# A change to a kernel

A Trainium2 kernel in raw Bass. Each change is traced through the code before it is run; then its result is given, and at the end why.

## The inputs

From the reference program:

~~~python
D_MODEL = 1024
BATCH = 1
SEQ = 512
DEPTH = 1
N_Q_HEADS = 8
N_KV_HEADS = 2
GROUP = N_Q_HEADS // N_KV_HEADS
HEAD_DIM = 64
ROT_DIM = HEAD_DIM // 4
ROPE_THETA = 500000.0
WINDOW = 128
ATTN_BLOCK = 128
ATTN_WIDTH = N_Q_HEADS * HEAD_DIM
KV_WIDTH = N_KV_HEADS * HEAD_DIM
HGRN_HEADS = 4
HGRN_KEY_DIM = 128
HGRN_VAL_DIM = 128
HGRN_KEY_WIDTH = HGRN_HEADS * HGRN_KEY_DIM
HGRN_WIDTH = HGRN_HEADS * HGRN_VAL_DIM
HGRN_CHUNK = 64
IN_SIZES = (ATTN_WIDTH, KV_WIDTH, KV_WIDTH,
            HGRN_KEY_WIDTH, HGRN_KEY_WIDTH, HGRN_WIDTH, HGRN_WIDTH,
            D_MODEL, D_MODEL)
IN_WIDTH = sum(IN_SIZES)
N_GROUPS = 4
EXPERTS_PER_GROUP = 8
N_EXPERTS = N_GROUPS * EXPERTS_PER_GROUP
TOP_K = 2
EXPERT_FF = 512
MOE_BLOCK = 128
NORM_EPS = 1e-6
CHUNK = 64
N_LEFT_CHUNKS = 8
BAND = (N_LEFT_CHUNKS + 1) * CHUNK
D_MIX = D_MODEL
D_ATTN = D_MIX // 2
N_HEADS = D_ATTN // HEAD_DIM
D_POOL = D_MIX - D_ATTN
POOL_WINDOWS = (2, 4, 8, 16)
N_POOL_GROUPS = len(POOL_WINDOWS)
def setup_inputs(seed=0):
    out = dict(first_inputs(seed))
    for name, value in second_inputs(seed + 1).items():
        if name != "x":
            out[name + "_2"] = value
    return out
def setup_inputs(seed=0):
    import zlib
    import numpy as np
    out = dict(_drawn_inputs(seed))
    spreads = {}
    factors = {'q_norm_w': 4.597,
     'k_norm_w': 7.335,
     'attn_sinks': 63.709,
     'hgrn_norm_w': 2.784,
     'b_router_group': 3.224,
     'q_norm_2': 7.971,
     'k_norm_2': 7.968}
    for name, (base, spread) in spreads.items():
        noise = np.random.default_rng([zlib.crc32(name.encode()), seed]).standard_normal(out[name].shape)
        drawn = base * np.exp(spread * noise) if base else spread * noise
        out[name] = __import__('jax').numpy.asarray(drawn.astype(out[name].dtype))
    for name, factor in factors.items():
        out[name] = (out[name] * factor).astype(out[name].dtype)
    return out
~~~

## The kernel

This version passes the check below. Parts that the changes do not touch are left out, as marked.

~~~python
from contextlib import ExitStack
import concourse.bass as bass
from concourse import mybir
ALU = mybir.AluOpType
ACT = mybir.ActivationFunctionType
AX = mybir.AxisListType
F32 = mybir.dt.float32
F32R = mybir.dt.float32r
I32 = mybir.dt.int32
U32 = mybir.dt.uint32
T, D, NB = 512, 1024, 4
EPS = 1e-6
WIN = 64
NE = 32
NP = NE // 2
GP = 4
FF = 512
# ... lines 18 to 30 left out
        self.sem, self.by, self.n, self.at, self.known = sem, by, 0, {}, False
# ... lines 32 to 34 left out
        assert self.known or key not in self.at, key
        self.at[key] = self.n
# ... lines 37 to 39 left out
class Port:
    def __init__(self, e):
        self.e, self.past = e, {}
    def wait_ge(self, sig, key):
        v = sig.value(key)
        if self.past.get(id(sig), 0) < v:
            self.past[id(sig)] = v
            self.e.wait_ge(sig.sem, v)
# ... lines 48 to 53 left out
class Banks:
    def __init__(self):
        self.held = [False] * 8
        self.at = 0
        self.lo, self.hi = 0, 8
    def span(self, lo, hi):
        self.lo, self.hi, self.at = lo, hi, lo
    def take(self, n=1):
        for _ in range(16):
            b = self.at
            if b % n == 0 and b + n <= self.hi and not any(self.held[b:b + n]):
                break
            self.at = self.at + 1 if self.at + 1 < self.hi else self.lo
        else:
            raise ValueError("no bank is free")
        self.at = b + n if b + n < self.hi else self.lo
# ... lines 70 to 78 left out
class Unit:
    def __init__(self, key, src, kc, n):
        self.key, self.src, self.kc, self.n = key, src, kc, n
        self.raw = self.hi = self.lo = self.slot = self.done = None
        self.raw_free, self.hl_free = [], []
        self.cut = kc * n
class Feed:
# ... lines 86 to 89 left out
    def split_hi(self):
        self.steps.append(("hi", self.first + self.split))
        self.rounded = True
    def split_lo(self):
        self.steps.append(("lo", self.first + self.split))
# ... lines 95 to 109 left out
        self.taken += 1
        return self.first + u
def units(key, w, k0, k1, c0, c1):
    out = []
    for k in range(k0, k1, 4):
        e = min(k + 4, k1)
        out.append(Unit(key, w[k * 128:e * 128, c0:c1].rearrange("(k p) n -> p k n", p=128), e - k, c1 - c0))
    return out
# ... lines 118 to 132 stand in the diff
    plan = []
    for half in range(2):
        o = half * 1408
        for i, (a, b) in enumerate(FCUTS):
            plan.extend(units((pre, "g", half, i), I[pre + "_w_gate_2"][0], 0, 8, o + a, o + b))
            plan.extend(units((pre, "u", half, i), I[pre + "_w_up_2"][0], 0, 8, o + a, o + b))
        for c in range(2):
            plan.extend(units((pre, "d", half, c), I[pre + "_w_down_2"][0], half * 11, half * 11 + 11,
                              c * 512, c * 512 + 512))
    return plan
INP = [("qa", 0, 512), ("kv", 512, 768), ("qh", 768, 1280), ("gh", 2304, 2816), ("fh", 1280, 1792), ("ih", 1792, 2304),
       ("za0", 2816, 3328), ("za1", 3328, 3840), ("zb0", 3840, 4352), ("zb1", 4352, 4864)]
ZS = ("za0", "za1", "zb0", "zb1")
def make_plan(I):
    p1 = []
    for n, a, b in INP:
        p1.extend(units((n,), I["w_in"][0], 0, 8, a, b))
    for c in range(2):
        p1.extend(units(("ba", c), I["w_branch_attn"][0], 0, 4, c * 512, c * 512 + 512))
        p1.extend(units(("bh", c), I["w_branch_hgrn"][0], 0, 4, c * 512, c * 512 + 512))
    for c in range(2):
        p1.extend(units(("wo", c), I["w_out"][0], 0, 8, c * 512, c * 512 + 512))
    p2 = make_plan_moe(I)
    p3 = make_plan_ffn(I, "ffn1")
    for c in (0, 1, 3, 2):
        p3.extend(units(("in2", c), I["w_in_2"][0], 0, 8, c * 512, c * 512 + 512))
    p4 = []
    for c in range(2):
        p4.extend(units(("wo2",), I["w_out_2"][0], 0, 8, c * 512, c * 512 + 512))
    return p1, p2, p3, p4, make_plan_ffn(I, "ffn2")
def interleave(main, side):
    def go():
        while main and next(main[0], 0) == 0:
            main.pop(0)
# ... lines 167 to 169 left out
    while main:
# ... lines 171 to 187 left out
def norm_order(S, feed, name, order):
    for tb in order:
# ... lines 190 to 192 left out
def schedule_mixer1(S, p1):
# ... lines 194 to 299 left out
    main = [dense_steps(S, feed, (n,), 2, 4) for n, _, _ in INP[2:]] + [branch_a()]
    feed.spread = True
    interleave(main, chain(attention(), hgrn()))
    feed.spread = False
    S.append(("r_load",))
    for c in range(2):
# ... lines 306 to 308 left out
        dense(S, feed, ("bh", c), 1, 4)
# ... lines 310 to 312 left out
def schedule_moe(S, loop):
# ... lines 314 to 318 left out
    if loop:
# ... lines 320 to 322 left out
    def product(kind, i):
        b = banks.take()
        for h in range(2):
            S.append(("gu", kind, i, h, b))
# ... lines 327 to 344 left out
    for i in range(NP):
        g, more = i // GP, i // GP + 1 < NP // GP
        if i and i % GP == 0 and more:
# ... lines 348 to 353 left out
        else:
            for q in range(GP):
# ... lines 356 to 363 left out
    combine(NP - 1)
def next_group(i, g, more, one, slots):
    if more:
        for c in range(2):
            one("cols", g + 1, 2 * (i % GP) + c)
        slots(GP * (g + 1) + i % GP)
def schedule_ffn(S, feed, pre, order):
    norm_order(S, feed, pre, order)
    for half in range(2):
        for gi, (a, b) in enumerate(FCUTS):
# ... lines 374 to 377 left out
def schedule_mixer2(S, feed, p4, first4):
# ... lines 379 to 385 left out
    main = [dense_steps(S, feed, ("in2", c), 2, 4) for c in (1, 3, 2)]
# ... lines 387 to 410 left out
    def side():
# ... lines 412 to 443 left out
        main.append(wo_steps(3))
        yield 1
        for n in range(4, 10):
# ... lines 447 to 451 left out
            if n % 2:
                main.append(wo_steps(3 - (n - 2) // 2))
# ... lines 454 to 457 left out
    interleave(main, side())
def program(nc, I, out):
# ... lines 460 to 462 left out
    KB = 1024
    ring = base
    arena = base + 64 * KB
    def at(name, off, shape, dt=F32):
        n = 4
        for s in shape[1:]:
            n *= s
        o = arena + int(off * KB)
        assert o % 32 == 0 and o + n <= end, (name, off, n, end - arena)
        return nc.alloc_sbuf_tensor_at(name, shape, dt, offset=o)
    with ctx:
        sigs = []
        def sig(name, by=1):
            s = Sig(ctx.enter_context(nc.semaphore(name)), by)
            sigs.append(s)
            return s
        PS = ctx.enter_context(nc.psum_tensor("PS", [128, 8, 512], F32))
        raw = [nc.alloc_sbuf_tensor_at(f"raw{i}", [128, 2048], F32, offset=ring + i * 8 * KB) for i in range(4)]
        hi = [nc.alloc_sbuf_tensor_at(f"hi{i}", [128, 2048], F32R, offset=ring + (4 + i) * 8 * KB) for i in range(2)]
# ... lines 482 to 490 stand in the diff
        SM = at("SM", 19.25, [128, 176])
        def cst(n):
            o, w = CW[n]
            return C1[:, o:o + w]
        def bc(a, axis, shape):
            return a.unsqueeze(axis).broadcast_to(shape)
        ident, ones = cst("ident"), cst("ones")
# ... lines 498 to 512 left out
        xs1 = at("xs", 64, [128, NB, D])
# ... lines 514 to 520 left out
        pTb = [at("pTb0", 84, [128, 2, 4, 128]), nc.alloc_sbuf_tensor_at("pTb1", [128, 2, 4, 128], F32, offset=spare)]
        attnT = at("attnT", 132, [128, 4, T])
        stg = [at("stg0", 140, [128, 512]), nc.alloc_sbuf_tensor_at("stg1", [128, 512], F32, offset=spare + 4 * KB)]
        sq = at("sq", 116, [128, 2, 640])
        ANG, KF, CS, SN = (at(n, 128 + 0.125 * i, [128, 4, 8]) for i, n in enumerate(("ANG", "KF", "CSt", "SNt")))
# ... lines 526 to 542 left out
        St = at("St", 120, [128, 128])
        QB = at("QB", 120.5, [128, T])
        KN = at("KN", 122.5, [128, 3, 128])
        TK = nc.alloc_sbuf_tensor_at("TK", [128, T], F32, offset=spare)
        hss = at("hss", 31.5, [128, 16])
        eb = at("eb", 31.5625, [128, 4])
        hTh, hTl = at("hTh", 64, [128, 4, T], F32R), at("hTl", 72, [128, 4, T], F32R)
        aTh, aTl = at("aTh", 96, [128, 4, T], F32R), at("aTl", 80, [128, 4, T], F32R)
# ... lines 551 to 574 stand in the diff
            ro[0] += n
            assert ro[0] <= 1600
            return RT[:, o:o + n]
        lg, le = Lg[:, :, 0:4], Lg[:, :, 4:36].rearrange("p b (g j) -> p b g j", g=4)
        gm, gtop, m1, top1, m2, top2, gsum, e2, den = (rt(4) for _ in range(9))
        g1h, dlg = (rt(16).rearrange("p (b n) -> p b n", b=4) for _ in range(2))
        lsel, o1, l2, o2 = (rt(32).rearrange("p (b j) -> p b j", b=4) for _ in range(4))
        ls, *OO = (rt(128).rearrange("p (b g j) -> p b g j", b=4, g=4) for _ in range(3))
# ... lines 583 to 585 left out
        FNB = at("FNB", 128, [128, D])
        xs_f = {"ffn1": at("xs_ffn1", 32, [128, NB, D]), "ffn2": at("xs_ffn2", 112.5, [128, NB, D])}
# ... lines 588 to 590 left out
        xs2 = at("xs2", 32, [128, NB, D])
        xh2, xl2 = at("xh2", 48, [128, 8, T], F32R), at("xl2", 64, [128, 8, T], F32R)
        qn, kn, v2 = (at(n, 80 + 8 * i, [128, NB, 512]) for i, n in enumerate(("qn2", "kn2", "v2")))
# ... lines 594 to 596 left out
        P2 = [[at(f"P2{i}{k}", o, [128, 4, 128]) for k, o in enumerate(os)]
              for i, os in enumerate(((136.5, 138.5, 140.5, 24), (26, 28, 30, 92.25)))]
        Bt = at("Bt", 32, [128, 8, 256])
        QW = at("QW", 21, [128, 2, 64])
        QS2 = at("QS2", 21.5, [128, 64])
        S4 = at("S4", 21.75, [128, 32])
        PW = at("PW", 22, [128, 4, 128])
        pTh, pTl = at("pTh", 48, [128, 4, T], F32R), at("pTl", 56, [128, 4, T], F32R)
        a2h, a2l = at("a2h", 64, [128, 4, T], F32R), at("a2l", 72, [128, 4, T], F32R)
        W0 = [at(f"PP{i}", 80 + 2.0625 * i, [128, 16 + T]) for i in range(2)]
        dd = [at(f"dd{i}", 84.25 + 2 * i, [128, T]) for i in range(4)]
# ... lines 608 to 614 stand in the diff
        p_norm, a_norm, v_norm = sig("p_turned"), sig("a_norm"), sig("v_norm")
        a_hi, v_lo, g_lo = sig("a_rounded"), sig("v_rest"), sig("g_rest")
        p_mm, a_ev, v_ev = sig("p_product"), sig("a_evicted"), sig("v_evicted")
        p_at, a_at, v_at = sig("p_attn"), sig("a_attn"), sig("v_attn")
        p_hg, a_hg, v_hg, g_hg = sig("p_hgrn"), sig("a_hgrn"), sig("v_hgrn"), sig("g_hgrn")
        p_rt, a_rt, v_rt, g_rt = sig("p_route"), sig("a_route"), sig("v_route"), sig("g_route")
        p_m2, a_m2, v_m2, g_m2 = sig("p_mix2"), sig("a_mix2"), sig("v_mix2"), sig("g_mix2")
# ... lines 622 to 628 stand in the diff
        first_moe, first3 = len(p1), len(p1) + len(p2)
        first4 = first3 + len(p3)
        first5 = first4 + len(p4)
        def split_events(u):
            if U[u].cut < U[u].kc * U[u].n:
                return [(a_hi, u), (v_lo, u), (g_lo, u)]
            return [(a_hi, u), (v_lo, u)]
        def place(first, n, raws, his, los, at_raw, at_hl):
            for j in range(n):
                u = U[first + j]
                r, h = j % len(raws), j % len(his)
                u.raw, u.hi, u.lo = raws[r], his[h], los[h]
                u.raw_free = at_raw[r] if j < len(raws) else split_events(first + j - len(raws))
                u.hl_free = at_hl[h] if j < len(his) else [U[first + j - len(his)].done]
        for group, first, n in ((p1, 0, len(p1)), (p2, first_moe, len(p2)), (p3, first3, len(p3)), (p5, first5, len(p5))):
            for j in range(n):
                key = group[j].key
                ui = sum(1 for q in group[:j] if q.key == key)
                if group is not p2:
                    nbk = 4 if key[0][:3] != "ffn" or key[1] == "d" else (FCUTS[key[3]][1] - FCUTS[key[3]][0]) // 128
                    group[j].done = (p_mm, (key, ui, nbk - 1))
        main, again = Moe("", False), Moe("l_", True)
        for u in p2:
            u.done = (main.p, u.key)
        for u in p4:
            u.cut = 1024
        for j, u in enumerate(p4):
            u.done = (p_m2, ("wo2", 0, j // 2, j % 2))
        def ends(first, n, k, f):
            return [f(max(u for u in range(first, first + n) if (u - first) % k == i)) for i in range(k)]
        place(0, len(p1), raw[0:3], hi, lo, [[]] * 3, [[]] * 2)
# ... lines 660 to 680 stand in the diff
        before.extend(norm_before_moe)
        before.extend((("hn_turn",), ("logits",), ("hn_split",)))
        schedule_moe(experts, False)
        schedule_moe(experts_again, True)
        feed3 = Feed(after, p3, first3, 2)
        schedule_ffn(after, feed3, "ffn1", (0, 1, 2, 3))
        schedule_mixer2(after, feed3, p4, first4)
# ... lines 688 to 690 left out
        NORMS = {
# ... lines 692 to 696 left out
        def x_ready(port, name, tb):
            if name == "n1":
                port.wait_ge(d_x[tb], 0)
            elif name == "hn":
                port.wait_ge(v_ev, (("wo", 1), tb))
            elif name == "ffn1":
                port.wait_ge(main.v, ("x", NP - 1, tb, 1))
            elif name == "ffn2":
                port.wait_ge(v_m2, ("x", tb, 1))
            else:
                port.wait_ge(v_ev, (("ffn1" if name == "n2" else "ffn2", "d", 1, 1), tb))
# ... lines 708 to 710 left out
        def operand(key):
            n = key[0]
            if n in ("ba", "bh"):
                xh, xl = (aTh, aTl) if n == "ba" else (hTh, hTl)
                def ready(port, k):
                    port.wait_ge(a_hg, ("aT" if n == "ba" else "hTh", k))
                    port.wait_ge(v_hg, ("aTl" if n == "ba" else "hTl", k))
                return xh, xl, False, ready
            if n == "wo":
                def ready(port, k):
                    port.wait_ge(v_ev, ("mT", k))
# ... lines 722 to 724 left out
            if n in ("ffn1", "ffn2"):
                if key[1] == "d":
                    def ready(port, k):
                        port.wait_ge(v_ev, ("h", n, key[2], k))
# ... lines 729 to 738 left out
        def sp_program(sp):
            e = sp.e
            e.dma_start(C1[:, 0:128], I["c_f32"][:, 0:128]).then_inc(*d_first(0))
            e.dma_start(SM[:, 0:68], I["c_par"]).then_inc(*d_first(1))
            for tb in range(NB):
                e.dma_start(x_sb[:, tb, :], I["x"][0, tb * 128:tb * 128 + 128, :]).then_inc(*d_x[tb](0))
            def load(u, w):
                q = U[u]
                dst = q.raw[:, 0:q.kc * q.n].rearrange("p (k n) -> p k n", k=q.kc)
                e.dma_start(dst, q.src).then_inc(*w[q.slot](u))
            for u in range(3):
                load(u, d_w)
            e.dma_start(C1[:, 128:NC1], I["c_f32"][:, 128:NC1]).then_inc(*d_const(0))
            e.dma_start(M1[:, :], I["c_m1"]).then_inc(*d_const(1))
            e.dma_start(MK[:, :], I["c_mask"]).then_inc(*d_const(2))
            e.dma_start(POS[:, :], I["positions"]).then_inc(*d_const(3))
            e.dma_start(WQK[:, :, :].rearrange("p h d -> p (h d)"),
                        I["qk_norm"].partition_broadcast(128)[:, 0, :]).then_inc(*d_const(4))
            e.dma_start(HNW[:, :], I["hgrn_norm_w"].partition_broadcast(128)[:, 0, :]).then_inc(*d_const(5))
# ... lines 758 to 764 stand in the diff
                    sp.wait_ge(s, k)
                load(u, d_w)
            sp.wait_ge(v_ev, (("ffn2", "d", 1, 1), 3))
            e.dma_start(FNB[:, :], I["final_norm_2"].partition_broadcast(128)[:, 0, :]).then_inc(*d_late(0))
            for tb in range(NB):
                sp.wait_ge(v_norm, ("final", "x", tb))
                e.dma_start(out[0, tb * 128:tb * 128 + 128, :], ot[:, tb, :]).then_inc(*d_out(tb))
            sp.wait_ge(d_out, NB - 1)
            sp.wait_ge(d_z[0], 14)
            sp.wait_ge(d_z[1], 15)
        def sp_again(sp):
# ... lines 776 to 783 stand in the diff
            def rest(u):
                q = U[u]
                if q.cut == q.kc * q.n:
                    return
                c, w = q.cut, q.kc * q.n
                pool.wait_ge(a_hi, u)
                pool.e.tensor_tensor(q.lo[:, c:w], q.raw[:, c:w], q.hi[:, c:w].bitcast(F32), ALU.subtract).then_inc(*g_lo(u))
            return rest
        def pool_program(pool):
# ... lines 793 to 805 left out
            def r_load():
                pool.wait_ge(v_hg, ("hTl", 3))
                e.dma_start(n2b[:, :], I["norm2_w"].partition_broadcast(128)[:, 0, :]).then_inc(*d_r(0))
                e.dma_start(WR[:, :, :], I["w_router"]).then_inc(*d_r(1))
                e.dma_start(BR[:, :], I["b_router"].partition_broadcast(128)[:, 0, :]).then_inc(*d_r(2))
            def hg_scaled(h, lv, p):
                i = 8 * h + lv
                pool.wait_ge(a_hg, ("dec", h, lv))
                pool.wait_ge(v_hg, ("kk", h))
# ... lines 815 to 836 left out
                                    hn[:, tb, :].rearrange("t (p k) -> t k p", k=8),
                                    hnh[:, tb, :].bitcast(F32).rearrange("t (k p) -> t k p", k=8),
                                    ALU.subtract).then_inc(*g_rt(("hnl", tb)))
            todo = {"z_load": z_load, "r_load": r_load, "hg_scaled": hg_scaled, "hg_tail2": hg_tail2, "hg_tail3": hg_tail3,
                    "hg_var": hg_var, "hn_split": hn_split, "lo": rest}
            for name, *a in before + experts:
                if name in todo:
# ... lines 844 to 850 stand in the diff
            def m2_bias():
                pool.wait_ge(v_norm, ("n2", "l", 7))
                e.dma_start(Bt[:, :, :], I["rel_tile"]).then_inc(*d_bt(0))
                pool.wait_ge(d_bt, 0)
                e.tensor_tensor(Bt[:, :, 128:256], Bt[:, :, 128:256], bc(cst("cmask"), 1, [128, 8, 128]),
                                ALU.add).then_inc(*g_m2("bias"))
                pool.wait_ge(v_ev, (("ffn1", "d", 1, 1), 3))
# ... lines 858 to 865 left out
            def m2_pool():
                pool.wait_ge(a_m2, ("T", 1, 3))
                for q, w in enumerate(W0):
# ... lines 869 to 891 left out
            todo = {"m2_load": m2_load, "m2_bias": m2_bias, "m2_norm": m2_norm, "m2_pool": m2_pool, "lo": rest}
# ... lines 893 to 897 left out
        def pe_moe(pe, m, freed, todo):
# ... lines 899 to 902 left out
            def cols(g, c, b):
                pe.wait_ge(m.v, ("S", g))
                if not m.loop:
# ... lines 906 to 915 left out
            def slots_(i, b1, b2):
                q = 2 * (i % GP)
# ... lines 918 to 920 left out
                    x = e.transpose(PS[:, b1, tb * 128:tb * 128 + 128], sv[tb], ident)
                x.then_inc(*m.p(("ST", i)))
                freed[b1] = [(m.a, ("ST", i))]
                if not m.loop:
                    pe.wait_ge(v_rt, "we")
                taken(b2)
                for tb in range(NB):
# ... lines 928 to 935 stand in the diff
            def gu(kind, i, h, b):
# ... lines 937 to 950 stand in the diff
                taken(b)
                for j in range(4):
                    x = e.transpose(PS[:, b, j * 128:j * 128 + 128], HF[:, j, :], ident)
                x.then_inc(*m.p(("HT", i)))
                freed[b] = [(m.a, ("HT", i))]
            def down(i, b):
# ... lines 957 to 971 stand in the diff
                taken(b)
                pe.wait_ge(m.v, ("YL", i, c))
                pe.wait_ge(m.a, ("ST", i))
                e.matmul(PS[:, b, :], ST[i % 6][:, tb, :], YH[:, c, :], start=True, stop=False)
                e.matmul(PS[:, b, :], ST[i % 6][:, tb, :], YL[:, c, :], start=False,
                         stop=True).then_inc(*m.p(("back", i, tb, c)))
                freed[b] = [(m.v, ("x", i, tb, c))]
            todo.update({"cols": cols, "slots": slots_, "gu": gu, "turn_h": turn_h, "down": down, "combine": combine})
        def pe_program(pe):
# ... lines 981 to 985 left out
            def turn(name):
                xs, _, _, _, order = NORMS[name]
                for tb in order:
                    for c in range(8):
                        pe.wait_ge(d_first, 1)
                        pe.wait_ge(v_norm, (name, "x", tb))
                        if tb == order[0]:
                            taken(c)
                        x = e.transpose(PS[:, c, tb * 128:tb * 128 + 128], xs[:, tb, c * 128:c * 128 + 128], ident)
                        if tb == order[3]:
                            x.then_inc(*p_norm((name, c)))
                            freed[c] = [(v_norm, (name, "l", c))]
            def mm(key, ui, i, u):
                q = U[u]
# ... lines 1000 to 1005 left out
                h, l = (x[:, 0:q.kc * q.n].rearrange("p (k n) -> p k n", k=q.kc) for x in (q.hi, q.lo))
                o = PS[:, i, 0:q.n if still else 512]
                k0 = 4 * ui
                final = u + 1 == len(U) or U[u + 1].key != key
                for kk in range(q.kc):
                    k = k0 + kk
                    s0, s1 = k == 0, final and kk == q.kc - 1
                    ready(pe, k)
                    c = slice(i * 128, i * 128 + 128)
                    if still:
                        e.matmul(o, xh[:, k, c], h[:, kk, :], start=s0, stop=False)
                        e.matmul(o, xh[:, k, c], l[:, kk, :], start=False, stop=False)
                        x = e.matmul(o, xl[:, k, c], h[:, kk, :], start=False, stop=s1)
                    else:
                        e.matmul(o, h[:, kk, c], xh[:, k, :], start=s0, stop=False)
                        e.matmul(o, h[:, kk, c], xl[:, k, :], start=False, stop=False)
                        x = e.matmul(o, l[:, kk, c], xh[:, k, :], start=False, stop=s1)
                x.then_inc(*p_mm((key, ui, i)))
            def ev(key, i):
                scalar = key[0] in by_scalar or (key[0] in ("ffn1", "ffn2") and key[1] == "g") or (key[0] == "in2" and key[1] != 0)
                freed[i] = [(a_ev if scalar else v_ev, (key, i))]
# ... lines 1027 to 1041 left out
            def at_scores(it, b):
# ... lines 1043 to 1048 left out
                for par in range(2):
                    for jj in range(2):
                        x = e.matmul(PS[:, b + par, jj * 256:jj * 256 + W],
                                     qT[par * 64:par * 64 + 64, 2 * j + jj, n * 128:n * 128 + 128],
# ... lines 1053 to 1075 left out
            def hg_products(h, lv, p, b):
                taken(b)
                if lv == 7:
                    pe.wait_ge(a_ev, (("qh",), h))
                    pe.wait_ge(v_hg, ("kk", h))
# ... lines 1081 to 1144 left out
            def route(b):
# ... lines 1146 to 1148 left out
                for tb in range(NB):
                    for q in range(tb + 1):
                        x = e.matmul(PS[:, b, tb * 32:tb * 32 + 32], OU[:, 0:128] if q < tb else OU[:, 128:256], M[:, q, :],
                                     start=q == 0, stop=q == tb)
                for q in range(NB):
                    x = e.matmul(PS[:, b, 128:160], OU[:, 0:128], M[:, q, :], start=q == 0, stop=q == 3)
# ... lines 1155 to 1159 left out
            pe_moe(pe, main, freed, todo)
# ... lines 1161 to 1210 left out
            def wo2(tb, c, half):
# ... lines 1212 to 1221 left out
                h, l = U[u].hi, U[u].lo
                for kk in range(4):
                    w, t = slice(kk * 512, kk * 512 + 512), slice(tb * 128, tb * 128 + 128)
                    e.matmul(PS[:, c, :], xa[:, kk, t], h[:, w], start=half + kk == 0, stop=False)
                    e.matmul(PS[:, c, :], xa[:, kk, t], l[:, w], start=False, stop=False)
                    x = e.matmul(PS[:, c, :], xb[:, kk, t], h[:, w], start=False, stop=half == 1 and kk == 3)
# ... lines 1228 to 1234 left out
        def pe_again(pe):
            todo = {}
            pe_moe(pe, again, {}, todo)
            for name, *a in experts_again:
                if name in todo:
                    todo[name](*a)
        def act_moe(act, m, todo):
            e = act.e
# ... lines 1243 to 1249 stand in the diff
                if i >= 6:
# ... lines 1251 to 1270 stand in the diff
        def act_program(act):
            e = act.e
            def rounded(u):
                q = U[u]
                w = q.kc * q.n
                act.wait_ge(d_w[q.slot], u)
                for s, k in q.hl_free:
                    act.wait_ge(s, k)
                e.copy(q.hi[:, 0:w], q.raw[:, 0:w]).then_inc(*a_hi(u))
# ... lines 1280 to 1304 left out
            def ev(key, i):
# ... lines 1306 to 1309 left out
                done = (key, i)
                if n == "kv":
                    e.copy(qkn[:, i, 8:10, :].rearrange("p h d -> p (h d)"), PS[:, i, 0:128]).then_inc(*a_ev((key, i, "k")))
                    e.copy(vn[:, i, :], PS[:, i, 128:256]).then_inc(*a_ev(done))
                elif n == "qh":
                    e.activation(qh[:, i, :], o, ACT.Silu).then_inc(*a_ev(done))
                elif n == "fh":
                    e.copy(bb[:, i, :], o).then_inc(*a_ev(done))
                elif n == "ih":
                    e.copy(vh[:, i, :], o).then_inc(*a_ev(done))
                elif n == "gh":
                    act.wait_ge(a_at, "cos")
                    e.copy(gs[:, i, :], o).then_inc(*a_ev(done))
                elif n in ZS:
# ... lines 1324 to 1327 left out
                    e.copy(stg[c % 2][:, :], o).then_inc(*a_ev(done))
                    act.wait_ge(a_ev, done)
# ... lines 1330 to 1335 left out
                elif n == "bh":
                    c = key[1]
                    act.wait_ge(v_ev, ("m", c, i))
                    e.copy(mTh[:, 4 * c + i, :], zr[c][2 * i][:, :]).then_inc(*a_ev(("mT", 4 * c + i)))
                elif n in ("ffn1", "ffn2"):
                    if key[1] == "g":
                        prior = earlier_gate(key[2], key[3], i)
                        if prior:
                            act.wait_ge(v_ev, ("h", n, *prior))
                        e.activation(sg4[i][:, :], o, ACT.Silu).then_inc(*a_ev(done))
                    elif key[1] == "u":
                        f = FCUTS[key[3]][0] // 128 + i
                        act.wait_ge(v_ev, (key, i))
# ... lines 1349 to 1351 left out
                elif n == "in2" and key[1] == 1:
                    e.copy(kn[:, i, :], o).then_inc(*a_ev(done))
                elif n == "in2" and key[1] == 3:
                    e.copy(up[:, i, 16:16 + T], o).then_inc(*a_ev(done))
                elif n == "in2" and key[1] == 2:
                    e.copy(v2[:, i, :], o).then_inc(*a_ev(done))
            def at_square():
                act.wait_ge(v_ev, (("qa",), 3))
# ... lines 1360 to 1402 left out
            def hg_scan(h):
                if h >= 2:
                    act.wait_ge(v_hg, ("kk", h - 2))
# ... lines 1406 to 1469 left out
            act_moe(act, main, todo)
            todo["hi"] = rounded
# ... lines 1472 to 1475 left out
            def m2_norm(w):
                src, qs = (qn, kn)[w], QS2[:, 32 * w:32 * w + 32]
                for i in range(NB):
                    act.wait_ge(a_ev if w else v_ev, (("in2", w), i))
# ... lines 1480 to 1512 left out
            todo = {"norm": norm, "turn": turn, "ev": ev, "m2_norm": m2_norm, "m2_T": m2_T, "m2_scores": m2_scores,
                    "m2_turn": m2_turn, "m2_values": m2_values, "m2_pooled": m2_pooled, "final": final, "hi": todo["hi"]}
# ... lines 1515 to 1517 left out
        def act_again(act):
            todo = {}
            act_moe(act, again, todo)
# ... lines 1521 to 1523 left out
        def dve_moe(dve, m, todo):
            e = dve.e
            def choose(g):
                if m.loop:
                    dve.wait_ge(m.v, "rk")
                if g:
                    dve.wait_ge(m.p, ("ws", GP * g - 1))
                pick(g)
            def pick(g):
                n = 2 * GP
                e.tensor_tensor(SE[:, :, :, :], bc(rkm[:, :, n * g:n * g + n], 3, [128, NB, n, WIN]),
                                cst("iota").unsqueeze(1).unsqueeze(1).broadcast_to([128, NB, n, WIN]),
                                ALU.is_equal).then_inc(*m.v(("S", g)))
            def slots_(i, b1, b2):
                dve.wait_ge(m.p, ("ws", i))
                if i >= 8:
                    dve.wait_ge(m.v, ("YL", i - 8, 1))
                for q in range(2):
                    e.tensor_copy(ws[64 * q:64 * q + 64, i % 8:i % 8 + 1],
# ... lines 1543 to 1549 stand in the diff
                                PS[:, bu, :].rearrange("p (f j) -> p j f", j=4), ALU.mult).then_inc(*m.v(("H", i)))
            def down(i, b):
                for h in range(2):
                    dve.wait_ge(m.a, ("YH", i, h))
                    e.scalar_tensor_tensor(out=YL[:, h, :], in0=PS[:, b + h, :], scalar=ws[:, i % 8:i % 8 + 1],
                                           in1=YH[:, h, :].bitcast(F32), op0=ALU.mult, op1=ALU.subtract).then_inc(*m.v(("YL", i, h)))
            def combine(i, tb, c, b):
                v = x_sb[:, tb, c * 512:c * 512 + 512]
# ... lines 1558 to 1563 left out
        def dve_program(dve):
            e = dve.e
            def rest(u):
                q = U[u]
                c = q.cut
                dve.wait_ge(a_hi, u)
                e.tensor_tensor(q.lo[:, 0:c], q.raw[:, 0:c], q.hi[:, 0:c].bitcast(F32), ALU.subtract).then_inc(*v_lo(u))
            def norm_dve(name, tb):
                c = slice(tb, tb + 1)
                dve.wait_ge(a_norm, (name, "sq", tb))
                e.tensor_scalar(ms4[:, c], ss4[:, c], 1.0 / D, EPS, ALU.mult, ALU.add).then_inc(*v_norm((name, "ms", tb)))
# ... lines 1575 to 1587 left out
            def rope():
# ... lines 1589 to 1599 left out
                for q, cc in enumerate((-6.28125, -0.0019350051879882812, -3.0199159819567876e-07)):
# ... lines 1601 to 1627 left out
            def ev(key, i):
                n = key[0]
                o = PS[:, i, :]
                done = (key, i)
                if n == "qa":
                    dve.wait_ge(p_mm, (key, 1, i))
                    e.tensor_copy(qkn[:, i, 0:8, :].rearrange("p h d -> p (h d)"), o).then_inc(*v_ev(done))
                elif n == "ba":
# ... lines 1636 to 1639 left out
                    e.tensor_tensor(z[:, :], z[:, :], o, ALU.mult).then_inc(*v_ev(done))
                elif n == "bh":
# ... lines 1642 to 1645 left out
                    e.tensor_tensor(z1, z1, o, ALU.mult).then_inc(*v_ev(done))
                    dve.wait_ge(v_ev, done)
                    dve.wait_ge(v_ev, (("ba", c), i))
                    e.tensor_tensor(z0, z0, z1, ALU.add).then_inc(*v_ev(("m", c, i)))
                    dve.wait_ge(a_ev, ("mT", 4 * c + i))
                    e.tensor_tensor(mTl[:, 4 * c + i, :], z0, mTh[:, 4 * c + i, :].bitcast(F32),
                                    ALU.subtract).then_inc(*v_ev(("mT", 4 * c + i)))
                elif n == "wo":
                    v = x_sb[:, i, key[1] * 512:key[1] * 512 + 512]
                    dve.wait_ge(p_mm, (key, 1, i))
                    e.tensor_tensor(v, v, o, ALU.add).then_inc(*v_ev(done))
                elif n in ("ffn1", "ffn2") and key[1] == "u":
# ... lines 1658 to 1660 left out
                    e.tensor_tensor(sg4[i][:, :], sg4[i][:, :], o, ALU.mult).then_inc(*v_ev(done))
                    dve.wait_ge(a_ev, ("h", n, key[2], f))
                    e.tensor_tensor(ftl[:, f, :], sg4[i][:, :], fth[:, f, :].bitcast(F32),
                                    ALU.subtract).then_inc(*v_ev(("h", n, key[2], f)))
                elif n in ("ffn1", "ffn2") and key[1] == "d":
                    v = x_sb[:, i, key[3] * 512:key[3] * 512 + 512]
                    dve.wait_ge(p_mm, (key, 2, i))
                    if key[2]:
                        dve.wait_ge(v_ev, ((n, "d", 0, key[3]), i))
                    e.scalar_tensor_tensor(out=v, in0=o, scalar=0.5, in1=v, op0=ALU.mult, op1=ALU.add).then_inc(*v_ev(done))
                elif n == "in2" and key[1] == 0:
                    dve.wait_ge(p_mm, (key, 1, i))
                    e.tensor_copy(qn[:, i, :], o).then_inc(*v_ev(done))
# ... lines 1674 to 1688 left out
            def at_rope():
# ... lines 1690 to 1694 left out
                for q, (x, w) in enumerate(((x1, cb), (x2, sb_), (x2, cb), (x1, sb_))):
# ... lines 1696 to 1735 left out
            def hg_zero():
                dve.wait_ge(p_at, ("val", 7))
                for q, A in enumerate(AT):
# ... lines 1739 to 1745 left out
            def hg_scan(h):
# ... lines 1747 to 1749 left out
                e.tensor_copy(kh[:, h, :], E[h % 2][:, :]).then_inc(*v_hg(("kk", h)))
            def hg_decay(h, lv, p):
# ... lines 1752 to 1755 left out
                dve.wait_ge(v_hg, ("kk", 3))
# ... lines 1757 to 1791 left out
            def hg_tail2(h):
                dve.wait_ge(a_hg, ("QB", h))
                e.tensor_tensor(QB[:, :], QB[:, :], qh[:, h, :], ALU.mult).then_inc(*v_hg(("QB", h)))
                if h == 3:
                    dve.wait_ge(p_hg, ("pr", 3, 7))
                    for c in range(4):
                        dve.wait_ge(a_hg, ("aT", c))
                        e.tensor_tensor(aTl[:, c, :], attnT[:, c, :], aTh[:, c, :].bitcast(F32),
                                        ALU.subtract).then_inc(*v_hg(("aTl", c)))
# ... lines 1801 to 1830 left out
            def norm_hn(tb):
                norm_dve("hn", tb)
                dve.wait_ge(d_r, 2)
                e.scalar_tensor_tensor(out=hn[:, tb, :], in0=x_sb[:, tb, :], scalar=rs4[:, tb:tb + 1], in1=n2b[:, :], op0=ALU.mult,
# ... lines 1835 to 1843 left out
            def first_max(n, v, size, dec, m, eq, s):
# ... lines 1845 to 1849 left out
                e.tensor_tensor(eq, eq, bc(dec, 1, full), ALU.mult).then_inc(*v_rt((n, "order")))
                dve.wait_ge(v_rt, (n, "order"))
# ... lines 1852 to 1854 left out
            def route(b):
                dec8 = cst("dec8")
                e.tensor_copy(OU[:, 0:128], ones).then_inc(*v_rt(("ou", 0)))
                e.tensor_copy(OU[:, 128:256], cst("ustrict")).then_inc(*v_rt(("ou", 1)))
# ... lines 1859 to 1871 left out
                for k, o in enumerate((o1, o2)):
# ... lines 1873 to 1912 left out
            pick = dve_moe(dve, main, todo)
            todo["lo"] = rest
# ... lines 1915 to 1936 left out
            def m2_scores(n):
# ... lines 1938 to 1949 left out
                done = "s"
                if Wf:
                    done = "far"
# ... lines 1953 to 1955 left out
                dve.wait_ge(v_m2, (done, n))
# ... lines 1957 to 1989 left out
            todo = {"norm": norm, "turn": turn, "ev": ev, "m2_norm": m2_norm, "m2_scores": m2_scores, "m2_weights": m2_weights,
                    "m2_values": m2_values, "m2_pooled": m2_pooled, "wo2": wo2, "final": final, "lo": todo["lo"]}
# ... lines 1992 to 1994 left out
        def dve_again(dve):
            todo = {}
            dve_moe(dve, again, todo)
            dve.e.tensor_scalar(rkm, rkm, -float(WIN), None, ALU.add).then_inc(*again.v("rk"))
# ... lines 1999 to 2001 left out
        engines = (("sp", sp_program, sp_again), ("act", act_program, act_again), ("dve", dve_program, dve_again),
# ... lines 2003 to 2010 left out
        cleared = [*again.w, again.p, again.a, again.v]
        def meet(e, name):
            e.drain().then_inc(here, 1)
            if name == "sp":
# ... lines 2015 to 2077 left out
NAMES = ["x", "w_in", "hgrn_norm_w", "w_branch_attn", "w_branch_hgrn", "w_out", "norm2_w", "w_gate_experts",
         "w_up_experts", "w_down_experts", "ffn1_w_gate_2", "ffn1_w_up_2", "ffn1_w_down_2", "w_in_2", "q_norm_2", "k_norm_2",
         "pool_w_2", "w_out_2", "ffn2_w_gate_2", "ffn2_w_up_2", "ffn2_w_down_2", "final_norm_2"]
def kernel(**inputs):
# ... lines 2082 to 2107 left out
    I = {n: nc.dram_tensor("in_" + n, a.shape, mybir.dt.from_np(a.dtype), kind="ExternalInput").ap()
         for n, a in arrays.items()}
    out = nc.dram_tensor("out_0", (1, T, D), F32, kind="ExternalOutput").ap()
    program(nc, I, out)
    r = run(nc, [{"in_" + n: a for n, a in arrays.items()}], core_ids=[0])
    return r.results[0]["out_0"]
~~~

## The check

Each version is built for the chip and then run in the instruction-level simulator with its race detector on. The run must end, and the outputs must be finite and agree with the reference within bounds. A version can fail by a data race, a semaphore race, a deadlock, NaN or inf, wrong values, a read of memory that it has not written, or a refusal by the build. The simulator fills memory that was never written with NaN and refuses most reads of bytes that still belong to an earlier tile. The race detector takes semaphore waits and drains, with what follows from them, as order. Queue order serves between TensorE's matmuls and transposes, except in the row-tile case below; on another engine it does not order a compute instruction's write after an earlier compute instruction's read, whatever the distance. It also counts as data races, when nothing orders them, two engines on one PSUM bank and 32-partition quadrant, reads included; two matmuls from different row tiles of one tiling mode into one bank and quadrant; and two Pool instructions in which different Q7 cores both read or both write the same 16 partitions, the cores being counted from each operand's start partition. A wait on an engine's compute instruction covers its earlier compute instructions. Most reads of SBUF or PSUM bytes last written under another tensor's name are refused, padding included.

## Change 1, to the kernel above

~~~diff
--- before.py
+++ after.py
@@ -118,15 +118,9 @@
 def make_plan_moe(I):
     plan = []
     for i in range(NP):
-        for kind, name in (("g", "w_gate_experts"), ("u", "w_up_experts")):
-            for h in range(2):
-                for q in range(2):
-                    w = I[name][0, 2 * i + q].rearrange("(p k) n -> p k n", k=8)
-                    plan.append(Unit((kind, i, h), w[:, 4 * h:4 * h + 4, :], 4, FF))
-        for h in range(2):
+        for kind, name, k in (("g", "w_gate_experts", 8), ("u", "w_up_experts", 8), ("d", "w_down_experts", 4)):
             for q in range(2):
-                w = I["w_down_experts"][0, 2 * i + q].rearrange("(p k) n -> p k n", k=4)
-                plan.append(Unit(("d", i, h), w[:, 2 * h:2 * h + 2, :], 2, D))
+                plan.append(Unit((kind, i), I[name][0, 2 * i + q].rearrange("(p k) n -> p k n", k=k), k, 4096 // k))
     return plan
 FCUTS = [(0, 512), (512, 1024), (1024, 1408)]
 def make_plan_ffn(I, pre):
@@ -482,9 +476,8 @@
         lo = [nc.alloc_sbuf_tensor_at(f"lo{i}", [128, 2048], F32R, offset=ring + (6 + i) * 8 * KB) for i in range(2)]
         rawr = [nc.alloc_sbuf_tensor_at(f"rawr{i}", [128, 2048], F32R, offset=ring + i * 8 * KB) for i in range(4)]
         spare = ring + 24 * KB
-        rawx = at("rawx", 21, [128, 2048])
-        rawy = at("rawy", 134, [128, 2048])
-        rawz = [nc.alloc_sbuf_tensor_at(f"rawz{i}", [128, 2048], F32, offset=ring + (4 + i) * 8 * KB) for i in range(4)]
+        big = [nc.alloc_sbuf_tensor_at(f"big{i}", [128, 4096], F32, offset=ring + i * 16 * KB) for i in range(4)]
+        big.append(at("big4", 127.84375, [128, 4096]))
         zsp = nc.dram_tensor("zsp", [16, 128, 512], F32)
         x_sb = at("x_sb", 0, [128, NB, D])
         C1 = at("C1", 16, [128, NC1])
@@ -551,24 +544,24 @@
         mTh, mTl = at("mTh", 32, [128, 8, T], F32R), at("mTl", 48, [128, 8, T], F32R)
         zr = [[at(f"zr{c}{i}", o[i // 4] + 2 * (i % 4), [128, 512]) for i in range(8)]
               for c, o in enumerate(((40, 56), (112, 120)))]
-        n2b = at("n2b", 128, [128, D])
+        n2b = at("n2b", 21, [128, D])
         WR = at("WR", 29, [128, 8, 36])
         BR = at("BR", 30.25, [128, 36])
         hn = at("hn", 32, [128, NB, D])
         hnT = at("hnT", 48, [128, 8, T])
         hnh, hnl = at("hnh", 64, [128, NB, D], F32R), at("hnl", 80, [128, NB, D], F32R)
         Lg = at("Lg", 104, [128, 4, 36])
-        OU = at("OU", 133, [128, 256], F32R)
+        OU = at("OU", 28, [128, 256], F32R)
         RT = at("RT", 105, [128, 1600])
         M = at("M", 31, [128, 4, 32], F32R)
-        WE = at("WE", 132, [128, 256])
+        WE = at("WE", 27, [128, 256])
         rkm = WE[:, 0:128].rearrange("p (b e) -> p b e", b=4)
         we = WE[:, 128:256].rearrange("p (b e) -> p b e", b=4)
         SE = at("SE", 96, [128, NB, 2 * GP, WIN], F32R)
         XG = [at(f"XG{i}", 32 + 16 * i, [128, 8, GP * 128]) for i in range(2)]
         YH, YL = at("YH", 104, [128, 2, 512], F32R), at("YL", 108, [128, 2, 512], F32R)
         ST = [at(f"ST{i}", 112 + 2 * i, [128, NB, 128], F32R) for i in range(6)]
-        SG, HF, HT = (at(n, 124 + 2 * i, [128, 4, 128]) for i, n in enumerate(("SG", "HF", "HT")))
+        SG, HF, HT = (at(n, 21 + 2 * i, [128, 4, 128]) for i, n in enumerate(("SG", "HF", "HT")))
         ro = [0]
         def rt(n):
             o = ro[0]
@@ -608,7 +601,8 @@
         ot = at("ot", 32, [128, NB, D])
         d_first, d_const, d_late, d_out = (sig("d_" + n, 16) for n in ("first", "const", "late", "out"))
         d_x = [sig(f"d_x{i}", 16) for i in range(NB)]
-        d_w = [sig(f"d_w{i}", 16) for i in range(10)]
+        d_w = [sig(f"d_w{i}", 16) for i in range(4)]
+        d_big = [sig(f"d_big{i}", 16) for i in range(5)]
         d_z = [sig(f"d_z{i}", 16) for i in range(2)]
         d_zr = [sig(f"d_zr{i}", 16) for i in range(8)]
         d_r, d_b, d_bt = sig("d_router", 16), sig("d_small", 16), sig("d_bias", 16)
@@ -622,7 +616,7 @@
         class Moe:
             def __init__(self, n, loop):
                 self.loop = loop
-                self.w = [sig(f"{n}d_w{i}", 16) for i in range(10)] if loop else d_w
+                self.w = [sig(f"{n}d_big{i}", 16) for i in range(5)] if loop else d_big
                 self.p, self.a, self.v = sig(n + "p_moe"), sig(n + "a_moe"), sig(n + "v_moe")
         p1, p2, p3, p4, p5 = make_plan(I)
         U = p1 + p2 + p3 + p4 + p5
@@ -660,21 +654,22 @@
         r1, h1 = ends(0, len(p1), 3, split_events), ends(0, len(p1), 2, lambda u: [U[u].done])
         hg_done = [(g_hg, ("hg", 3)), (v_hg, ("hTl", 3)), (a_at, ("o", 7))]
         z_done = [(d_z[0], 14), (d_z[1], 15)]
-        moe_raw = [raw[3], rawx, rawy, *raw[0:3], *rawz]
-        moe_first = [hg_done + z_done, hg_done, hg_done + z_done + [(v_hg, ("aTl", 3))], *r1, h1[0], h1[1], h1[0], h1[1]]
+        done_bh = [(v_ev, (("bh", 1), 3)), (v_hg, ("aTl", 3))]
+        order = [big[4], big[1], big[0], big[2], big[3]]
+        moe_first = [hg_done + z_done + done_bh, hg_done + z_done + r1[2], r1[0] + r1[1], h1[0] + h1[1], h1[0] + h1[1]]
         for j, u in enumerate(p2):
-            u.slot = j % 10
-            u.raw = moe_raw[u.slot]
-            u.raw_free = moe_first[j] if j < 10 else [p2[j - 10].done]
-        r2 = ends(first_moe, len(p2), 10, lambda u: [U[u].done])
-        place(first3, len(p3), raw, hi, lo, [r2[3], r2[4], r2[5], r2[0]], [r2[6] + r2[8], r2[7] + r2[9]])
+            u.slot = j % 5
+            u.raw = order[u.slot]
+            u.raw_free = moe_first[j] if j < 5 else [p2[j - 5].done]
+        r2 = ends(first_moe, len(p2), 5, lambda u: [U[u].done])
+        place(first3, len(p3), raw, hi, lo, [r2[2], r2[2], r2[1], r2[1]], [r2[3] + r2[4], r2[3] + r2[4]])
         r3, h3 = ends(first3, len(p3), 4, split_events), ends(first3, len(p3), 2, lambda u: [U[u].done])
         whi = hi + lo
         place(first4, len(p4), raw, whi, rawr, r3, [h3[0], h3[1], h3[0], h3[1]])
         h4 = [[(p_m2, ("wo2", 0, j // 2, j % 2))] for j in range(4)]
         place(first5, len(p5), raw, hi, lo, h4, [h4[0] + h4[2], h4[1] + h4[3]])
         for u in p1 + p3 + p4 + p5:
-            u.slot = moe_raw.index(u.raw)
+            u.slot = raw.index(u.raw)
         before, experts, experts_again, after = [], [], [], []
         schedule_mixer1(before, p1)
         norm_before_moe = [("hn", tb) for tb in range(NB)]
@@ -758,7 +753,7 @@
             for u in range(3, first3):
                 for s, k in U[u].raw_free:
                     sp.wait_ge(s, k)
-                load(u, d_w)
+                load(u, d_w if u < first_moe else d_big)
             yield
             for u in range(first3, len(U)):
                 for s, k in U[u].raw_free:
@@ -776,8 +771,8 @@
             e = sp.e
             for j, q in enumerate(p2):
                 u = first_moe + j
-                if j >= 10:
-                    sp.wait_ge(again.p, p2[j - 10].key)
+                if j >= 5:
+                    sp.wait_ge(again.p, p2[j - 5].key)
                 dst = q.raw[:, 0:q.kc * q.n].rearrange("p (k n) -> p k n", k=q.kc)
                 e.dma_start(dst, q.src).then_inc(*again.w[q.slot](u))
         def pool_split(pool):
@@ -844,7 +839,7 @@
                     todo[name](*a)
             yield
             def m2_load():
-                pool.wait_ge(main.p, ("d", NP - 1, 1))
+                pool.wait_ge(main.p, ("d", NP - 1))
                 e.dma_start(QW[:, 0, :], I["q_norm_2"].partition_broadcast(128)[:, 0, :]).then_inc(*d_b(0))
                 e.dma_start(QW[:, 1, :], I["k_norm_2"].partition_broadcast(128)[:, 0, :]).then_inc(*d_b(1))
                 e.dma_start(PW[:, :, :], I["pool_w_2"][0].rearrange("g c d -> c g d")).then_inc(*d_b(2))
@@ -928,8 +923,8 @@
                     x = e.matmul(PS[:, b2, 0:2], sv[tb], we[:, tb, 2 * i:2 * i + 2], start=tb == 0, stop=tb == 3)
                 x.then_inc(*m.p(("ws", i)))
                 freed[b2] = [(m.v, ("ws", i, 1))]
-            def loaded(kind, i, h):
-                u = first_moe + 12 * i + {"g": 0, "u": 4, "d": 8}[kind] + 2 * h
+            def loaded(kind, i):
+                u = first_moe + 6 * i + {"g": 0, "u": 2, "d": 4}[kind]
                 for q in range(2):
                     pe.wait_ge(m.w[U[u + q].slot], u + q)
                 return U[u].raw, U[u + 1].raw
@@ -937,14 +932,15 @@
                 if h == 0:
                     taken(b)
                     pe.wait_ge(m.a, ("XG", i // GP, 7))
-                w = loaded(kind, i, h)
+                w = loaded(kind, i)
                 for kk in range(4):
                     k = 4 * h + kk
                     for q in range(2):
                         s = 128 * (i % GP) + 64 * q
                         x = e.matmul(PS[64 * q:64 * q + 64, b, :], XG[(i // GP) % 2][:, k, s:s + 64],
-                                     w[q][:, kk * 512:kk * 512 + 512], start=k == 0, stop=k == 7)
-                x.then_inc(*m.p((kind, i, h)))
+                                     w[q][:, k * 512:k * 512 + 512], start=k == 0, stop=k == 7)
+                if h:
+                    x.then_inc(*m.p((kind, i)))
                 freed[b] = [(m.a, ("SG", i)) if kind == "g" else (m.v, ("H", i))]
             def turn_h(i, b):
                 pe.wait_ge(m.v, ("H", i))
@@ -957,15 +953,13 @@
                 pe.wait_ge(m.a, ("HT", i))
                 taken(b)
                 taken(b + 1)
-                for h in range(2):
-                    w = loaded("d", i, h)
-                    for jj in range(2):
-                        j = 2 * h + jj
-                        for c in range(2):
-                            for q in range(2):
-                                x = e.matmul(PS[64 * q:64 * q + 64, b + c, :], HT[:, j, 64 * q:64 * q + 64],
-                                             w[q][:, jj * D + c * 512:jj * D + c * 512 + 512], start=j == 0, stop=j == 3)
-                    x.then_inc(*m.p(("d", i, h)))
+                w = loaded("d", i)
+                for j in range(4):
+                    for c in range(2):
+                        for q in range(2):
+                            x = e.matmul(PS[64 * q:64 * q + 64, b + c, :], HT[:, j, 64 * q:64 * q + 64],
+                                         w[q][:, j * D + c * 512:j * D + c * 512 + 512], start=j == 0, stop=j == 3)
+                x.then_inc(*m.p(("d", i)))
                 for c in range(2):
                     freed[b + c] = [(m.v, ("YL", i, c))]
             def combine(i, tb, c, b):
@@ -1243,7 +1237,7 @@
             def cols(g, c, b):
                 act.wait_ge(m.p, ("cols", g, c))
                 if g >= 2:
-                    act.wait_ge(m.p, ("u", GP * (g - 1) - 1, 1))
+                    act.wait_ge(m.p, ("u", GP * (g - 1) - 1))
                 e.copy(XG[g % 2][:, c, :], PS[:, b, :]).then_inc(*m.a(("XG", g, c)))
             def slots_(i, b1, b2):
                 act.wait_ge(m.p, ("ST", i))
@@ -1251,20 +1245,20 @@
                     act.wait_ge(m.p, ("back", i - 6, 3, 1))
                 e.copy(ST[i % 6][:, :, :].rearrange("p b t -> p (b t)"), PS[:, b1, :]).then_inc(*m.a(("ST", i)))
             def hidden(i, bg, bu):
-                act.wait_ge(m.p, ("g", i, 1))
+                act.wait_ge(m.p, ("g", i))
                 if i:
                     act.wait_ge(m.v, ("H", i - 1))
                 e.activation(SG[:, :, :].rearrange("p j f -> p (j f)"), PS[:, bg, :], ACT.Silu).then_inc(*m.a(("SG", i)))
             def turn_h(i, b):
                 act.wait_ge(m.p, ("HT", i))
                 if i:
-                    act.wait_ge(m.p, ("d", i - 1, 1))
+                    act.wait_ge(m.p, ("d", i - 1))
                 e.copy(HT[:, :, :].rearrange("p j f -> p (j f)"), PS[:, b, :]).then_inc(*m.a(("HT", i)))
             def down(i, b):
                 act.wait_ge(m.v, ("ws", i, 1))
                 if i:
                     act.wait_ge(m.p, ("back", i - 1, 3, 1))
-                act.wait_ge(m.p, ("d", i, 1))
+                act.wait_ge(m.p, ("d", i))
                 for h in range(2):
                     e.activation(YH[:, h, :], PS[:, b + h, :], ACT.Copy, scale=ws[:, i % 8:i % 8 + 1]).then_inc(*m.a(("YH", i, h)))
             todo.update({"cols": cols, "slots": slots_, "hidden": hidden, "turn_h": turn_h, "down": down})
@@ -1543,7 +1537,7 @@
                                   PS[64 * q:64 * q + 64, b2, q:q + 1]).then_inc(*m.v(("ws", i, q)))
             def hidden(i, bg, bu):
                 dve.wait_ge(m.a, ("SG", i))
-                dve.wait_ge(m.p, ("u", i, 1))
+                dve.wait_ge(m.p, ("u", i))
                 if i:
                     dve.wait_ge(m.p, ("HT", i - 1))
                 e.tensor_tensor(HF[:, :, :], SG[:, :, :].rearrange("p j f -> p (j f)").rearrange("p (f j) -> p j f", j=4),
~~~

### Trace

1. Hunks in order.
- `make_plan_moe`: six units of 4096 columns per `i` (g, u, d, each q=0,1); 96 units; keys lose `h`.
- Tiles: `rawx`, `rawy`, `rawz` go; `big[0..3]` of 16 KB tile the ring; `big4` sits at arena 127.84375 KB.
- Moves: `n2b` to 21, `OU` to 28, `WE` to 27, `SG`/`HF`/`HT` to 21/23/25.
- Semaphores: `d_w` has 4, `d_big` 5, the loop has its own 5.
- `moe_first`, `order`, `slot`, `r2`, `place` for p3: modulo 5, new free lists, `done_bh`.
- `sp_program`, `sp_again`: `d_big` for p2, distance 5.
- `m2_load`, `loaded`, `gu`, `down`, and the ACT and DVE waits: keys without `h`.

2. Plan and indices. For i=0 the units are 0,1 (g), 2,3 (u), 4,5 (d). `loaded` uses `6 * i + {"g": 0, "u": 2, "d": 4}`; for i=15, d gives 94 and 95, the last two of 96. g and u hold k=8 times 512, d holds 4 times 1024; both are 4096 columns, 16 KB. `gu` at h=1 reads `k * 512` up to 7*512+512 = 4096. `down` reads `j * D + c * 512` up to 3072+512+512 = 4096. The indices fit.

3. Slots. `u.slot = j % 5`, `d_big` by slot. Unit 5 reuses slot 0 and waits `p2[0].done`, that is `(main.p, ("g", 0))`. That increment now sits under `if h:`, on the last product of g, after both halves have read the tile. A middle unit, j=50 (g of i=8, q=1... 50 = 6*8+2, so u of i=8), waits unit 45 (6*7+3, u of i=7). j=95 waits unit 90 (g of i=15). Can this lock? Unit 5, needed by d of 0, waits only for g of 0, which needs units 0 and 1. No cycle. Each slot has one DMA in flight, since its successor waits for PE, which waited for the slot's semaphore.

4. Products. `PS[64 * q:64 * q + 64, b, :]` with K=128: two column tiles, disjoint quadrants, as earlier. Start flags are at k==0 and j==0 per quadrant pair. `x` exists at the increment. HT is released by `("d", i - 1)`, now after all four j. XG waits `("u", GP * (g - 1) - 1)`: for g=2, u of i=3, after the last product. All close on PE's in-order completion.

5. Moved tiles. `SG` 21..23, `HF` 23..25, `HT` 25..27, `WE` 27..28, `OU` 28..29, `WR` from 29. Among these moved tiles no overlap except `n2b` 21..25 with SG, HF. n2b's reader is DVE in `norm_hn`; SG is written after `("g", 0)`, whose XG comes from the hn that DVE produced. Ordered. WE survives into the loop because HT stops at 27. `r_load` writes n2b after `(v_hg, ("hTl", 3))`; the old `rawx` in these bytes waited `hg_done`, which adds `("hg", 3)` and `("o", 7)`. DVE's `hg_tail2(3)` waits `(a_hg, ("aT", c))`, ACT work on the attention output, so `("o", 7)` is plausibly covered; the line computing hTl is left out.

6. After the experts. QW at 21 and PW at 22 are loaded after `("d", NP - 1)`; SG and HF were consumed before HT, which d reads. p3's `raw` 0,1 lie in `big[0]` (slot 2) and take `r2[2]`; raw 2,3 lie in `big[1]` (slot 1) and take `r2[1]`; hi and lo lie in `big[2]`, `big[3]`, slots 3 and 4. The lists match.

7. First loads in the ring. `big[1]` waits `hg_done + z_done + r1[2]`, covering raw2 and the spare part (`TK`, `stg1`, `pTb1`). `big[0]` waits `r1[0] + r1[1]`; `big[2]` and `big[3]` wait both `h1`. Every sub-tile has its reader listed.

8. Space of big4: 127.84375 + 16 = 143.84375 KB of arena, start 130912 bytes, a multiple of 32. With 64 KB of ring this is 207.84375 KB, within about 208 KB; `base` and `end` are left out, so the total cannot be formed. `ST[5]` ends at 124, clear.

9. What did the bytes 127.84375..143.84375 hold? attnT 132..140: its readers are covered by `("aTl", 3)`. stg0 140..142: `z_done`. But `zr[1]` has offsets (112, 120), so `zr[1][7]` is at 120+6 = 126..128 KB. big4 therefore covers its last 160 bytes, columns 472..511. Old `n2b` started at 128 and `rawy` at 134, so this overlap is new.

10. Does `done_bh` protect zr[1][7]? It waits `(v_ev, (("bh", 1), 3))`. In DVE's `ev` for "bh":
`e.tensor_tensor(z1, z1, o, ALU.mult).then_inc(*v_ev(done))`, then waits, then
`e.tensor_tensor(z0, z0, z1, ALU.add).then_inc(*v_ev(("m", c, i)))`.
ACT's `e.copy(mTh..., zr[c][2 * i]...)` after `("m", c, i)` shows z0 is `zr[c][2*i]`, so z1 is the odd tile: for c=1, i=3, `zr[1][7]`. (The assignment line itself is left out.) The wait is met by the multiplication, one DVE instruction before the add that reads z1. So SP may issue big4's first DMA while that add is still to read columns 472..511.

11. Does another SP wait cover the add? p2[0] has no wait on `("m", 1, 3)`. Earlier SP waits belong to p1 loads: the last wo unit waits the split of the unit three before, the first wo unit: `a_hi` and `v_lo`. If that `v_lo` stood on DVE's queue after the bh evictions, it would cover the add. Its hi/lo slot is freed by the unit two before, `("ba", 1)`, so the split can stand ahead of bh(1)'s evictions, to be ready for the next products. `Feed`'s order is left out, so this cover is not shown by any printed line. The later `r1` waits belong to p2[1] and p2[2], after the p2[0] load has been issued.

12. Weighing. Slots, keys, products and the moved tiles close. The one open access is the first load of big4 against the DVE add reading the end of `zr[1][7]`: the wait names the multiplication instead of the sum. Nothing printed orders the DMA's write after that read, which the detector would report as a data race. The remaining doubt is a cover by the left-out split order; space in the arena is a smaller doubt. The forecast is a data race on those 160 bytes.

Verdict before the run: it fails with a data race (chance of passing: 33 in 100).

### Result

The version failed with a data race.

~~~text
RaceCondition: Single-core race (core 0)
READ(zr17_146) without proper synchronization with prior op WRITE(big4_65) that updates d_big0 to 16, but this READ only waited on d_big0 >= 0. The prior op is SDMA packets on HWDGE queue of SP (qSPDynamicHW) engines 0,1,2,3,4,5,6,7,8,9,10,11,12,13,14,15 (#40 on engine 0).
Prior Instruction I-318 :  SP DMACopy wait:S[v_evicted]>=34 out=[dt.float32@big4_65_set:[[4096, 128], [1, 4096]]] in=[dt.float32@in_w_gate_experts_set:[[4096, 128], [1, 4096]]] queue=qSPDynamicHW mode=Copy oob_is_err=True cce_op=AluOpType.bypass single_packet=False ant_dge_precooked=True  update:S[d_big0]+=16
Current Instruction I-3414 : DVE TensorTensor wait:S[v_evicted]>=34 out=[dt.float32@zr16_145_set:[[512, 128], [1, 512]]] in=[dt.float32@zr16_145_set:[[512, 128], [1, 512]], dt.float32@zr17_146_set:[[512, 128], [1, 512]]] op=AluOpType.add  update:S[v_evicted]++1
~~~

## Trying a fix

Step 10 found it: the DMA I-318 into `big4` waits `v_evicted>=34`, the `("bh", 1), 3` multiplication. The add I-3414 waits for the same 34 and reads `zr17` before its own increment makes 35. `done_bh` has to name that add, `("m", 1, 3)`.

~~~diff
--- before.py
+++ after.py
@@ -655,5 +655,5 @@
         hg_done = [(g_hg, ("hg", 3)), (v_hg, ("hTl", 3)), (a_at, ("o", 7))]
         z_done = [(d_z[0], 14), (d_z[1], 15)]
-        done_bh = [(v_ev, (("bh", 1), 3)), (v_hg, ("aTl", 3))]
+        done_bh = [(v_ev, ("m", 1, 3)), (v_hg, ("aTl", 3))]
         order = [big[4], big[1], big[0], big[2], big[3]]
         moe_first = [hg_done + z_done + done_bh, hg_done + z_done + r1[2], r1[0] + r1[1], h1[0] + h1[1], h1[0] + h1[1]]
~~~

The DMA into `big4` now waits for count 35, posted by the last instruction that reads `zr17`. The later `mTh` copy reads `zr16`, which ends at 126 KB, below `big4`. The add needs only inputs whose loads SP issued before the first expert load, so the wait closes no cycle. No space changes. The risk is a hidden fault in the moved tiles or in the later phases over `big4`, whose code is partly left out. Chance of passing: 85 in 100.

The patched version passed the check.

The pass confirms that waiting for the add orders the load into `big4`, and shows no second fault; the patched version was not run on a chip. The patch cures the fault and gives up only the start of that load during the add.

The forecast says that the add's inputs were all loads "SP issued". `z_load` stands in Pool's `todo`, so the reload of the `zr` tiles is likely Pool's; its body is left out. That the new wait closes no cycle therefore rests on the passing run, not on that sentence.

## Why change 1 failed

The deciding rule is in the code and the message: a wait for a compute instruction covers that instruction and the earlier compute instructions on its engine, not the next one, though that next one reads the same tile.

Before the change the nearest printed load buffers above `zr[1][7]` did not reach these bytes: `n2b` and `FNB` began at 128 and `rawy` at 134.

A chip could be harmed. The Trainium skill's architecture overview says engines run in parallel, ordered only by semaphores, so the add could take expert weights for z1; which access wins there is not run.

The trace in hindsight. The forecast was right. Step 10 decided it, on the 160 bytes found in step 9; recounting gives 131072 − 130912 = 160, which is 40 columns. Both steps hold.

Step 10 took z1 to be `zr[1][7]` although its assignment is left out; the tile names in the message bear this out. Step 11 left open a cover through the split order in `Feed`; the result shows there is none. Step 8 could not form the total because `base` and `end` are left out; the build placed `big4`, which closes that doubt. Step 5 called the cover of `("o", 7)` for `n2b` plausible, with the hTl line left out; the patched version keeps that placement and passes, so the check raises nothing there, while a chip is not run.

To carry over. When an enlarged load buffer takes in the tail of an older tile, work out the overlap in bytes and see that the load is ordered after every read of that tile. On each engine whose compute instructions read it, a wait for the last of them, or for a later compute instruction, does this, whether it stands at the load or follows from other waits. A signal from an earlier instruction that writes it, such as an in-place multiplication just before an add, does not cover that read.
